# A change to a kernel

A Trainium2 kernel in Tile for eight cores. Each change is traced through the code before it is run; then its result is given, and at the end why.

## The inputs

From the reference program:

~~~python
D_MODEL = 1024
BATCH = 1
SEQ = 256
DEPTH = 1
RET_HEADS = 4
RET_QK_DIM = 64
RET_V_DIM = 128
RET_CHUNK = 128
RET_WIDTH = RET_HEADS * RET_V_DIM
MOBA_HEADS = 8
MOBA_HEAD_DIM = 64
MOBA_WIDTH = MOBA_HEADS * MOBA_HEAD_DIM
MOBA_BLOCK = 256
MOBA_TOPK = 3
MOBA_QBLOCK = 64
REL_BUCKETS = 32
REL_MAX_DIST = 128
D_FF = -(-8 * D_MODEL // (3 * 256)) * 256
MIX_WIDTH = RET_WIDTH + MOBA_WIDTH
IN_COLS = 2 * RET_HEADS * RET_QK_DIM + 2 * RET_WIDTH + 3 * MOBA_WIDTH
EPS = 1e-6
ROPE_BASE = 10000.0
kernel_name = "hybrid_retention_moba_sandwich_block"
_drawn_inputs = setup_float32
def setup_float32(seed: int = 0) -> dict:
    key = jax.random.key(0)
    ks = jax.random.split(key, 12)
    f32 = jnp.float32
    def w(k, shape, fan_in):
        return jax.random.normal(k, shape, f32) * fan_in ** -0.5
    def gain(k):
        return 1.0 + 0.02 * jax.random.normal(k, (DEPTH, D_MODEL), f32)
    return {
        "x": jax.random.normal(ks[0], (BATCH, SEQ, D_MODEL), f32),
        "w_in": w(ks[1], (DEPTH, D_MODEL, IN_COLS), D_MODEL),
        "w_out": w(ks[2], (DEPTH, MIX_WIDTH, D_MODEL), MIX_WIDTH),
        "pre_mix_norm": gain(ks[3]),
        "post_mix_norm": gain(ks[4]),
        "pre_ffn_norm": gain(ks[5]),
        "post_ffn_norm": gain(ks[6]),
        "rel_bias": 0.5 * jax.random.normal(ks[7], (REL_BUCKETS, MOBA_HEADS), f32),
        "w_gate": w(ks[8], (DEPTH, D_MODEL, D_FF), D_MODEL),
        "w_up": w(ks[9], (DEPTH, D_MODEL, D_FF), D_MODEL),
        "w_down": w(ks[10], (DEPTH, D_FF, D_MODEL), D_FF),
    }
def setup_float32(seed=0):
    import zlib
    import numpy as np
    out = dict(_drawn_inputs(seed))
    spreads = {}
    factors = {'post_mix_norm': 3.484, 'pre_ffn_norm': 3.235, 'post_ffn_norm': 4.753}
    for name, (base, spread) in spreads.items():
        noise = np.random.default_rng([zlib.crc32(name.encode()), seed]).standard_normal(out[name].shape)
        drawn = base * np.exp(spread * noise) if base else spread * noise
        out[name] = __import__('jax').numpy.asarray(drawn.astype(out[name].dtype))
    for name, factor in factors.items():
        out[name] = (out[name] * factor).astype(out[name].dtype)
    return out
def setup_inputs():
    return {k: jnp.asarray(v).astype(jnp.bfloat16) for k, v in setup_float32(0).items()}
~~~

## The kernel

This version passes the check below.

~~~python
import math
import numpy as np
import ml_dtypes
import concourse.bass as bass
from concourse import mybir
BF = mybir.dt.bfloat16
F32 = mybir.dt.float32
ACTF = mybir.ActivationFunctionType
ALU = mybir.AluOpType
AX = mybir.AxisListType
ENG = mybir.EngineType
EPS = 1e-6
def input_shard_spec():
    c8 = ("core_a", "core_b", "hbm")
    return {
        "w_gate": (None, None, c8),
        "w_up": (None, None, c8),
        "w_down": (None, c8, None),
    }
def _consts():
    bf = ml_dtypes.bfloat16
    p = np.arange(128)
    bsum = (p[:, None] % 32 == p[None, :] % 32).astype(np.float32) / 1024
    esel = np.zeros((128, 2, 32), np.float32)
    for t in range(2):
        esel[p, t, t * 16 + p % 16] = 1.0
    half = 32
    inv = 10000.0 ** (-np.arange(half, dtype=np.float64) / half)
    pos = np.arange(256, dtype=np.float64)
    ang = pos[None, :] * inv[:, None]
    c, s = np.cos(ang), np.sin(ang)
    cos = np.concatenate([c, c, c / 8, c / 8], 0)
    sin = np.concatenate([s, -s, s / 8, -s / 8], 0)
    lg = np.log1p(-np.exp(np.linspace(math.log(1 / 32), math.log(1 / 512), 4)))
    ret = np.zeros((4, 128, 512), np.float32)
    for h in range(4):
        dq = np.exp((pos - 128) * lg[h])
        d = np.concatenate([np.tile(dq, (64, 1)), np.tile(1.0 / dq, (64, 1))], 0)
        ret[h] = np.concatenate([cos * d, sin * d], 1)
    n = 255 - np.arange(384)
    nn = np.maximum(n, 0)
    nf = np.maximum(nn, 1).astype(np.float32)
    large = 16 + (np.log(nf / np.float32(16)) / np.float32(math.log(128 / 16)) * np.float32(16)).astype(np.int32)
    large = np.minimum(large, 31)
    buck = np.where(nn < 16, nn, large)
    hot = np.zeros((33, 384), np.float32)
    m = np.arange(384)
    hot[buck, m] = np.where(n >= 0, 1.0, 0.0)
    hot[32, m] = np.where(n >= 0, 0.0, -1e30)
    sel = np.zeros((128, 128), np.float32)
    sel[p // 32, p] = 1.0
    sel = sel[0:4]
    return (bsum, esel.reshape(128, 64).astype(bf), sel.astype(bf),
            ret.astype(bf), hot.astype(bf))
def kernel(tc, ins, outs):
    nc = tc.nc
    out = outs[0]
    names = ("bsum", "esel", "sel", "ret", "hot")
    C = {k: nc.inline_tensor(a, "c_" + k) for k, a in zip(names, _consts())}
    x = ins["x"][0]
    w_in = ins["w_in"][0]
    w_out = ins["w_out"][0]
    with (
        tc.sbuf_pool(name="sb", bufs=1) as sb,
        tc.tile_pool(name="ps", bufs=1, space=bass.MemoryType.PSUM) as psp,
        tc.manual_schedule(engines={ENG.PE, ENG.Activation, ENG.DVE, ENG.SP}),
    ):
        def S(name, shape, dt=BF):
            return sb.tile(shape, dt, name=name, tag=name)
        def P(name, bank, shape, dt=F32):
            return psp.tile(shape, dt, name=name, tag=f"bank{bank}")
        x_sb = S("x_sb", [128, 2, 1024])
        win = S("win", [128, 8, 384])
        ident = S("ident", [128, 128])
        anti = S("anti", [128, 128])
        bsum = S("bsum", [128, 128], F32)
        esel = S("esel", [128, 2, 32])
        sel = S("sel", [4, 128])
        g4 = S("g4", [4, 3, 256])
        rtab = S("rtab", [128, 512])
        swap = S("swap", [128, 128])
        mask = S("mask", [128, 128])
        hot = S("hot", [33, 384])
        rb = S("rb", [33, 2])
        g1r = S("g1r", [8, 128])
        wout = S("wout", [128, 8, 1024])
        wgu = S("wgu", [128, 2, 8, 352])
        wd = S("wd", [128, 3, 1024])
        xs = S("xs", [128, 256])
        gn = S("gn", [128, 3, 256])
        eps = S("eps", [128, 1], F32)
        ones = S("ones", [128, 128])
        identf = S("identf", [128, 128], F32)
        junk = S("junk", [128, 512])
        def act(out, in_, f, **k):
            return nc.scalar.activation(out, in_, f, **k)
        def rsqrt(dst, src, n, tmp):
            act(tmp, src, ACTF.Ln, scale=1.0 / n, bias=eps[0:src.shape[0], :])
            act(dst, tmp, ACTF.Exp, scale=-0.5)
        mm = nc.tensor.matmul
        jp = P("jp", 7, [128, 512])
        def warm(n, cols=256):
            for _ in range(n):
                mm(jp[:, 0:cols], lhsT=junk[:, 0:128], rhs=junk[:, 0:cols], start=True, stop=True)
        xv = x.rearrange("(t p) f -> p t f", p=128)
        wv = w_in.rearrange("(k p) c -> p k c", p=128)
        wo = w_out.rearrange("(r p) n -> p r n", p=128)
        nc.sync.dma_start(out=x_sb[:, 0, :], in_=xv[:, 0, :])
        nc.sync.dma_start(out=wout[:, 0, 0:512], in_=wo[:, 0, 0:512])
        nc.scalar.dma_start(out=x_sb[:, 1, :], in_=xv[:, 1, :])
        nc.scalar.dma_start(out=hot[:], in_=C["hot"][:, :])
        nc.scalar.preload_act_table_set("natural_log_exp_and_others")
        nc.scalar.dma_start(out=g1r[:], in_=ins["pre_mix_norm"].rearrange("o (k p) -> (o k) p", p=128))
        for dst, base, mult, step, cmpop in ((ident, 0, 1, -1, ALU.is_equal), (identf, 0, 1, -1, ALU.is_equal),
                                             (anti, -127, 1, 1, ALU.is_equal), (mask, 0, -1, 1, ALU.is_ge)):
            nc.gpsimd.memset(dst[:], 1.0)
            nc.gpsimd.affine_select(out=dst[:], in_=dst[:], compare_op=cmpop, fill=0.0, base=base,
                                    pattern=[[step, 128]], channel_multiplier=mult)
        nc.vector.memset(junk[:], 0.0)
        nc.vector.memset(rb[:], 1.0)
        nc.vector.memset(eps[:], EPS)
        nc.vector.memset(ones[:], 1.0)
        warm(6)
        sw4 = swap[:].rearrange("p (b s c) -> p b s c", b=2, s=2)
        id4 = ident[:].rearrange("p (b s c) -> p b s c", b=2, s=2)
        for i in range(2):
            nc.vector.tensor_copy(sw4[:, :, i, :], id4[:, :, 1 - i, :])
        pid = nc.partition_id()
        j4 = pid % 4
        nc.sync.dma_start(out=rb[0:32, :], in_=ins["rel_bias"][:, bass.ds(j4 * 2, 2)])
        mixT = S("mixT", [128, 8, 32])
        mf = mixT[:].rearrange("p s f -> p (s f)")
        def front(arm, mid=None):
            def N(s):
                return f"{s}_{arm}"
            ss = S(N("ss"), [128, 2], F32)
            sq = S(N("sq"), [128, 1024])
            lr = S(N("lr"), [128, 2], F32)
            r1 = S(N("r1"), [128, 2], F32)
            warm(5)
            xt = [P(N(f"xt{i}"), 4 + i, [128, 4, 256], BF) for i in range(2)]
            for t in range(2):
                act(sq[:], x_sb[:, t, :], ACTF.Square, accum_out=ss[:, t:t + 1])
                for k in range(8):
                    nc.tensor.transpose(xt[k // 4][:, k % 4, t * 128:t * 128 + 128],
                                        x_sb[:, t, k * 128:k * 128 + 128], ident[:])
                if t == 0:
                    g1p = P(N("g1p"), 6, [128, 8], BF)
                    nc.tensor.transpose(g1p[:], g1r[:], ident[0:8, 0:8])
                    g1 = S(N("g1"), [128, 8], F32)
                    nc.vector.tensor_copy(g1[:], g1p[:])
            if arm == 1:
                mid()
            rsqrt(r1[:], ss[:], 1024, lr[:])
            hT = S(N("hT"), [128, 8, 256])
            for k in range(8):
                nc.vector.tensor_scalar(hT[:, k, :], xt[k // 4][:, k % 4, :], g1[:, k:k + 1], None, ALU.mult)
            A = P(N("A"), 0, [128, 256])
            B = P(N("B"), 1, [128, 256])
            V = P(N("V"), 2, [128, 2, 128])
            rbp = P(N("rbp"), 3, [128, 256])
            rbc = S(N("rbc"), [128, 256], F32)
            oA, oB, oV = (0, 256, 128) if arm == 0 else (0, 128, 256)
            def pA(T, o, kk):
                for k in range(kk, kk + 4):
                    mm(T[:], lhsT=win[:, k, o:o + 128], rhs=hT[:, k, :], start=k == 0, stop=k == 7)
            def pV(kk):
                for k in range(kk, kk + 4):
                    for t in range(2):
                        mm(V[:, t, :], lhsT=hT[:, k, t * 128:t * 128 + 128], rhs=win[:, k, oV:oV + 128],
                           start=k == 0 and t == 0, stop=k == 7 and t == 1)
            def pR():
                for t in range(2):
                    rt = r1[:, t:t + 1]
                    mm(rbp[:, t * 128:t * 128 + 128],
                       lhsT=bass.AP(tensor=rt.tensor, offset=rt.offset, ap=[rt.ap[0], [0, 128]]),
                       rhs=identf[:], start=True, stop=True)
                act(rbc[:], rbp[:], ACTF.Copy)
            v = S(N("v"), [128, 2, 128])
            def vevac():
                for t in range(2):
                    act(v[:, t, :], V[:, t, :], ACTF.Copy, scale=r1[:, t:t + 1])
            pA(A, oA, 0)
            if arm == 0:
                pA(A, oA, 4)
                pR()
            else:
                pA(B, oB, 0)
                pR()
                pA(A, oA, 4)
                pA(B, oB, 4)
            return (A, B, V, rbc, v, vevac, r1, lambda: pA(B, oB, 0), lambda: pA(B, oB, 4),
                    lambda: pV(0), lambda: pV(4))
        with tc.If(pid < 4) as cmp:
            for kk in (0, 4):
                for eng, o, c in ((nc.scalar, 0, 0), (nc.sync, 64, 256)):
                    eng.dma_start(out=win[:, kk:kk + 4, o:o + 64],
                                  in_=wv[:, kk:kk + 4, bass.ds(j4 * 64 + c, 64)])
            nc.sync.dma_start(out=rtab[:], in_=C["ret"][bass.ds(j4, 1), :, :].rearrange("o p f -> (o p) f"))
            for o, c in ((128, 512), (256, 1024)):
                for kk in (0, 4):
                    nc.sync.dma_start(out=win[:, kk:kk + 4, o:o + 128],
                                      in_=wv[:, kk:kk + 4, bass.ds(j4 * 128 + c, 128)])
            A, B, V, rbc, v, vevac, r1, B0, B4, V0, V4 = front(0)
            ab = S("ab", [128, 2, 256])
            for i in range(2):
                nc.vector.tensor_tensor(ab[:, i, :], A[:], rtab[:, i * 256:i * 256 + 256], ALU.mult)
            V0()
            qk = [P(f"qk{i}", 4 + i, [64, 256]) for i in range(2)]
            for i in range(2):
                mm(qk[i][:], lhsT=ident[:, i * 64:i * 64 + 64], rhs=ab[:, 0, :], start=True, stop=False)
            for i in range(2):
                mm(qk[i][:], lhsT=swap[:, i * 64:i * 64 + 64], rhs=ab[:, 1, :], start=False, stop=True)
            V4()
            qs = S("qs", [64, 256])
            ks = S("ks", [64, 256])
            nc.vector.tensor_tensor(qs[:], qk[0][:], rbc[0:64, :], ALU.mult)
            act(ks[:], qk[1][:], ACTF.Copy)
            vevac()
            std = P("std", 6, [128, 2, 128])
            sto = P("sto", 3, [128, 128])
            mm(std[:, 0, :], lhsT=ks[:, 0:128], rhs=qs[:, 0:128], start=True, stop=False)
            mm(std[:, 1, :], lhsT=ks[:, 128:256], rhs=qs[:, 128:256], start=False, stop=True)
            mm(sto[:], lhsT=ks[:, 0:128], rhs=qs[:, 128:256], start=True, stop=True)
            B0()
            B4()
            sd = S("sd", [128, 2, 128])
            so = S("so", [128, 128])
            for t in range(2):
                nc.vector.scalar_tensor_tensor(sd[:, t, :], std[:, t, :], r1[:, t:t + 1], mask[:], ALU.mult, ALU.mult)
            act(so[:], sto[:], ACTF.Copy, scale=r1[:, 0:1])
            gr = S("gr", [128, 256], F32)
            nc.vector.tensor_tensor(gr[:], B[:], rbc[:], ALU.mult)
            eg = S("eg", [128, 256], F32)
            grc = S("grc", [128, 256], F32)
            nc.vector.tensor_scalar(grc[:], gr[:], -40.0, None, ALU.max)
            orp = P("orp", 0, [128, 256])
            mm(orp[:, 0:128], lhsT=v[:, 0, :], rhs=sd[:, 0, :], start=True, stop=False)
            mm(orp[:, 128:256], lhsT=v[:, 0, :], rhs=so[:], start=False, stop=False)
            mm(orp[:, 128:256], lhsT=v[:, 1, :], rhs=sd[:, 1, :], start=False, stop=True)
            osq = S("osq", [128, 256])
            act(osq[:], orp[:], ACTF.Square)
            act(eg[:], grc[:], ACTF.Exp, scale=-1.0)
            ssp = P("ssp", 1, [128, 256])
            mm(ssp[:], lhsT=ones[:], rhs=osq[:], start=True, stop=True)
            warm(6)
            og = S("og", [128, 256], F32)
            nc.vector.tensor_tensor(og[:], gr[:], orp[:], ALU.mult)
            nc.vector.tensor_scalar(eg[:], eg[:], 1.0, None, ALU.add)
            nc.vector.reciprocal(eg[:], eg[:])
            nc.vector.tensor_tensor(og[:], og[:], eg[:], ALU.mult)
            lro = S("lro", [128, 256], F32)
            rro = S("rro", [128, 256], F32)
            act(lro[:], ssp[:], ACTF.Ln, scale=1.0 / 128, bias=eps[:])
            act(rro[:], lro[:], ACTF.Exp, scale=-0.5)
            nc.vector.tensor_tensor(mf, og[:], rro[:], ALU.mult)
        with cmp.Else():
            for kk in (0, 4):
                for g in range(2):
                    nc.sync.dma_start(out=win[:, kk:kk + 4, 128 * g:128 * g + 128],
                                      in_=wv[:, kk:kk + 4, bass.ds(j4 * 128 + 1536 + 512 * g, 128)])
            def vload(kk):
                nc.sync.dma_start(out=win[:, kk:kk + 4, 256:384],
                                  in_=wv[:, kk:kk + 4, bass.ds(j4 * 128 + 2560, 128)])
            vload(0)
            bias = S("bias", [128, 2, 256])
            bv = S("bv", [2, 384])
            def mid():
                bvp = P("bvp", 6, [2, 384])
                mm(bvp[:], lhsT=rb[:], rhs=hot[:], start=True, stop=True)
                act(bv[:], bvp[:], ACTF.Copy)
                for h in range(2):
                    b = bv[h:h + 1, 0:256]
                    nc.sync.dma_start(out=bias[:, h, :], in_=bass.AP(
                        tensor=b.tensor, offset=b.offset, ap=[b.ap[0], [1, 128], [1, 256]]))
                vload(4)
            A, B, V, rbc, v, vevac, r1, B0, B4, V0, V4 = front(1, mid)
            V0()
            mq = S("mq", [128, 256])
            mk = S("mk", [128, 256])
            nc.vector.scalar_tensor_tensor(mq[:], A[:], 0.125, rbc[:], ALU.mult, ALU.mult)
            nc.vector.tensor_tensor(mk[:], B[:], rbc[:], ALU.mult)
            seg = [(h, t) for h in range(2) for t in range(2)]
            sc = [P(f"sc{i}", 3 + i, [128, 128 + 128 * t]) for i, (h, t) in enumerate(seg)]
            for i, (h, t) in enumerate(seg):
                mm(sc[i][:], lhsT=mq[64 * h:64 * h + 64, t * 128:t * 128 + 128],
                   rhs=mk[64 * h:64 * h + 64, 0:128 + 128 * t], start=True, stop=False)
            for i, (h, t) in enumerate(seg):
                mm(sc[i][:], lhsT=anti[:], rhs=bias[:, h, 128 - 128 * t:256], start=False, stop=True)
            V4()
            nmx = S("nmx", [128, 4], F32)
            sm = S("sm", [128, 4], F32)
            rs = S("rs", [128, 4], F32)
            pr = [S(f"pr{i}", [128, 128 + 128 * t]) for i, (h, t) in enumerate(seg)]
            pt = [S(f"pt{i}", [128, 128 + 128 * t]) for i, (h, t) in enumerate(seg)]
            ptp = [P(f"ptp{i}", (0, 1, 3, 4)[i], [128, 128 + 128 * t], BF) for i, (h, t) in enumerate(seg)]
            rsp = P("rsp", 5, [128, 256])
            rsb = S("rsb", [128, 256], F32)
            om = P("om", 6, [128, 256])
            for i in range(4):
                nc.vector.tensor_reduce(nmx[:, i:i + 1], sc[i][:], AX.X, ALU.max, negate=True)
                act(pr[i][:], sc[i][:], ACTF.Exp, bias=nmx[:, i:i + 1], accum_out=sm[:, i:i + 1])
            def trans(i):
                for o in range(0, 128 + 128 * (i % 2), 128):
                    nc.tensor.transpose(ptp[i][:, o:o + 128], pr[i][:, o:o + 128], ident[:])
            def omul(h):
                rows = slice(64 * h, 64 * h + 64)
                a, b = pt[2 * h], pt[2 * h + 1]
                mm(om[rows, 0:128], lhsT=v[:, 0, rows], rhs=a[:], start=True, stop=False)
                mm(om[rows, 128:256], lhsT=v[:, 0, rows], rhs=b[:, 0:128], start=False, stop=False)
                mm(om[rows, 128:256], lhsT=v[:, 1, rows], rhs=b[:, 128:256], start=False, stop=True)
            def ptc(i):
                nc.vector.tensor_copy(pt[i][:], ptp[i][:])
            for i in range(4):
                trans(i)
            ptc(0)
            for t in range(2):
                nc.vector.tensor_scalar(v[:, t, :], V[:, t, :], r1[:, t:t + 1], None, ALU.mult)
            ptc(1)
            ptc(2)
            nc.vector.reciprocal(rs[:], sm[:])
            ptc(3)
            omul(0)
            for t in range(2):
                for h in range(2):
                    rt = rs[:, 2 * h + t:2 * h + t + 1]
                    mm(rsp[64 * h:64 * h + 64, t * 128:t * 128 + 128],
                       lhsT=bass.AP(tensor=rt.tensor, offset=rt.offset, ap=[rt.ap[0], [0, 64]]),
                       rhs=identf[:], start=True, stop=True)
            act(rsb[:], rsp[:], ACTF.Copy)
            omul(1)
            nc.vector.tensor_tensor(mf, om[:], rsb[:], ALU.mult)
        nc.sync.dma_start(out=wout[:, 0, 512:1024], in_=wo[:, 0, 512:1024])
        for a, b in ((1, 2), (2, 4), (4, 6), (6, 7), (7, 8)):
            nc.sync.dma_start(out=wout[:, a:b, :], in_=wo[:, a:b, :])
        nc.sync.dma_start(out=bsum[:], in_=C["bsum"][:, :])
        nc.sync.dma_start(out=esel[:].rearrange("p t m -> p (t m)"), in_=C["esel"][:, :])
        for q in range(4):
            nc.gpsimd.dma_start(out=xs[32 * q:32 * q + 32, :],
                                in_=x[bass.ds(pid * 32, 32), 256 * q:256 * q + 256])
        nc.gpsimd.dma_start(out=sel[:], in_=C["sel"][:, :])
        for i, nm in enumerate(("post_mix_norm", "pre_ffn_norm", "post_ffn_norm")):
            nc.gpsimd.dma_start(out=g4[:, i, :], in_=ins[nm].rearrange("o (q f) -> (o q) f", q=4))
        def wgu_load(h):
            for i, nm in enumerate(("w_gate", "w_up")):
                nc.sync.dma_start(
                    out=wgu[:, i, h::2, :],
                    in_=ins[nm][0].rearrange("(k two p) c -> two p k c", p=128, two=2)[h])
        nc.vector.memset(wgu[0:1, :, 0, 0:1], 0.0)
        wgu_load(0)
        e1 = S("e1", [128, 8, 32])
        h2s = [S(f"h2s{h}", [128, 128]) for h in range(2)]
        E2 = ((0, 0, 1), (0, 1, 2), (0, 2, 4), (1, 0, 4))
        e2 = [S(f"e2_{i}", [128, 8, 32 * (b - a)]) for i, (h, a, b) in enumerate(E2)]
        W3 = (512, 256, 128, 128)
        fs = [S(f"fs{c}", [128, 2, w]) for c, w in enumerate(W3)]
        e3 = [S(f"e3_{c}", [128, 2, w]) for c, w in enumerate(W3)]
        fin = S("fin", [128, 256])
        e4 = S("e4", [128, 8, 256])
        st = S("st", [128, 2, 4], F32)
        ng = 2 + len(E2) + len(W3)
        with tc.collective(replica_groups=[list(range(8))],
                           shared_outs=[e1[:], *[e[:] for e in e2], *[e[:] for e in e3], e4[:]], sems=ng) as cc:
            inc = cc.remote_dma_broadcast_einops(e1[:], mixT[:], remote_sem=cc.sems[0],
                                                 rearrange="R p S f -> S p R f")
            cc.wait_inc(cc.sems[0], inc, acquire=[e1[:]])
            gnp = [P(f"gnp{i}", 5 + i, [128, 2 - i, 256]) for i in range(2)]
            for i in range(2):
                mm(gnp[i][:].rearrange("p a f -> p (a f)"), lhsT=sel[:],
                   rhs=g4[:, 2 * i:min(2 * i + 2, 3), :].rearrange("p a f -> p (a f)"), start=True, stop=True)
            act(gn[:, 0:2, :], gnp[0][:], ACTF.Copy)
            xsq = S("xsq", [128, 256])
            xsg = S("xsg", [128, 256])
            nc.vector.memset(st[:], 0.0)
            act(xsq[:], xs[:], ACTF.Square, accum_out=st[:, 0, 3:4])
            act(gn[:, 2:3, :], gnp[1][:], ACTF.Copy)
            nc.vector.tensor_tensor(xsg[:], xs[:], gn[:, 1, :], ALU.mult)
            nc.vector.tensor_scalar(st[:, 0, 3:4], st[:, 0, 3:4], 1.0 + 2.0 ** -18, 256 * EPS, ALU.mult, ALU.add)
            warm(7)
            mx = [P(f"mx{h}", 4 - h, [128, 128]) for h in range(2)]
            mg = [S(f"mg{h}", [128, 128], F32) for h in range(2)]
            j0 = [S(f"j0{h}", [128, 128]) for h in range(2)]
            j1 = [S(f"j1{h}", [128, 128]) for h in range(2)]
            j2 = [S(f"j2{h}", [128, 128]) for h in range(2)]
            for h in range(2):
                for r in range(8):
                    for q in range(4):
                        o = 256 * q + 128 * h
                        mm(mx[h][32 * q:32 * q + 32, :], lhsT=e1[:, r, :],
                           rhs=wout[:, r, o:o + 128], start=r == 0, stop=r == 7)
            sb4 = P("sb4", 5, [128, 4])
            for h in range(2):
                c = slice(128 * h, 128 * h + 128)
                nc.vector.tensor_tensor(mg[h][:], mx[h][:], gn[:, 0, c], ALU.mult)
                act(j0[h][:], mx[h][:], ACTF.Square, accum_out=st[:, h, 0:1])
                nc.vector.tensor_tensor_reduce(out=j1[h][:], in0=mg[h][:], in1=mg[h][:], scale=1.0, scalar=0.0,
                                               op0=ALU.mult, op1=ALU.add, accum_out=st[:, h, 2:3])
                nc.vector.tensor_tensor_reduce(out=j2[h][:], in0=mg[h][:], in1=xs[:, c], scale=2.0, scalar=0.0,
                                               op0=ALU.mult, op1=ALU.add, accum_out=st[:, h, 1:2])
                if h == 1:
                    warm(4)
                mm(sb4[:], lhsT=bsum[:], rhs=st[:, h, :], start=h == 0, stop=h == 1)
            mgg = S("mgg", [128, 256])
            for h in range(2):
                c = slice(128 * h, 128 * h + 128)
                nc.vector.tensor_tensor(mgg[:, c], mg[h][:], gn[:, 1, c], ALU.mult)
            ld = S("ld", [128, 1], F32)
            d = S("d", [128, 1], F32)
            rm = S("rm", [128, 1], F32)
            u1 = S("u1", [128, 4], F32)
            t1 = S("t1", [128, 1], F32)
            lf = S("lf", [128, 1], F32)
            rf = S("rf", [128, 1])
            x1 = S("x1", [128, 256], F32)
            x2 = S("x2", [128, 256])
            act(ld[:], sb4[:, 0:1], ACTF.Ln, bias=eps[:])
            nc.vector.tensor_copy(u1[:], sb4[:])
            act(d[:], ld[:], ACTF.Exp, scale=0.5)
            nc.vector.tensor_scalar(t1[:], u1[:, 3:4], d[:], u1[:, 1:2], ALU.mult, ALU.add)
            act(lf[:], t1[:], ACTF.Ln, scale=d[:], bias=u1[:, 2:3])
            act(rf[:], lf[:], ACTF.Exp, scale=-0.5)
            act(rm[:], ld[:], ACTF.Exp, scale=-0.5)
            warm(5)
            xT = P("xT", 6, [128, 2, 128], BF)
            xTs = S("xTs", [128, 2, 128])
            for h in range(2):
                c = slice(128 * h, 128 * h + 128)
                nc.vector.scalar_tensor_tensor(x2[:, c], xsg[:, c], d[:], mgg[:, c], ALU.mult, ALU.add)
                nc.tensor.transpose(xT[:, h, :], x2[:, c], ident[:])
            nc.vector.tensor_copy(xTs[:], xT[:])
            rfp = P("rfp", 3, [128, 128])
            ra = rf[:]
            mm(rfp[:], lhsT=bass.AP(tensor=ra.tensor, offset=ra.offset, ap=[ra.ap[0], [0, 128]]), rhs=ident[:],
               start=True, stop=True)
            for h in range(2):
                nc.vector.tensor_tensor(h2s[h][:], xTs[:, h, :], rfp[:], ALU.mult)
            nc.vector.memset(wgu[0:1, :, 1, 0:1], 0.0)
            for h in range(2):
                c = slice(128 * h, 128 * h + 128)
                nc.vector.scalar_tensor_tensor(x1[:, c], mg[h][:], rm[:], xs[:, c], ALU.mult, ALU.add)
            wgu_load(1)
            nc.sync.dma_start(out=wd[:, 0:2, :],
                              in_=ins["w_down"][0, 0:256, :].rearrange("(k p) c -> p k c", p=128))
            nc.sync.dma_start(out=wd[0:96, 2, :], in_=ins["w_down"][0, 256:352, :])
            for i, (h, a, b) in enumerate(E2):
                inc = cc.remote_dma_broadcast_einops(e2[i][:], h2s[h][:, 32 * a:32 * b], remote_sem=cc.sems[1 + i],
                                                     repeat="R p f -> S p R f")
                cc.wait_inc(cc.sems[1 + i], inc, acquire=[e2[i][:]])
            warm(8)
            ffs = ((0, 128), (128, 128), (256, 96))
            gu = [[P(f"gu{i}{f}", f * 2 + i, [128, 256]) for f in range(3)] for i in range(2)]
            def ffn(p, q, i, f):
                o, m = ffs[f]
                h, a, b = E2[p]
                mm(gu[i][f][0:m, :], lhsT=wgu[:, i, 2 * q + h, o:o + m],
                   rhs=e2[p][:, :, 32 * (q - a):32 * (q - a) + 32],
                   start=(h == 0 and q == 0), stop=(h == 1 and q == 3))
            for p in range(3):
                for q in range(*E2[p][1:]):
                    for f in range(3):
                        for i in range(2):
                            ffn(p, q, i, f)
            aT = []
            for f in range(3):
                for i in range(2):
                    for q in range(4):
                        ffn(3, q, i, f)
                m = ffs[f][1]
                sgf = S(f"sgf{f}", [128, 256], F32)
                act(sgf[0:m, :], gu[0][f][0:m, :], ACTF.Silu)
                a = S(f"aT{f}", [128, 2, 8, 16])
                nc.vector.tensor_tensor(a[0:m].rearrange("p t s a -> p s t a"),
                                        sgf[0:m, :].rearrange("p (s t a) -> p s t a", s=8, t=2),
                                        gu[1][f][0:m, :].rearrange("p (s t a) -> p s t a", s=8, t=2), ALU.mult)
                aT.append(a)
            nc.scalar.preload_act_table_set("natural_log_exp_and_others")
            c0 = 0
            bank = iter((6, 0, 1, 2, 3, 4, 5, 6))
            for c, w in enumerate(W3):
                fp = [P(f"fp{c}{t}", next(bank), [128, w]) for t in range(2)]
                def dn(t, f):
                    m = ffs[f][1]
                    mm(fp[t][:], lhsT=aT[f][0:m, t].rearrange("p s a -> p (s a)"),
                       rhs=wd[0:m, f, c0:c0 + w], start=f == 0, stop=f == 2)
                for t, f in ((0, 0), (0, 1), (1, 0), (1, 1), (0, 2), (1, 2)) if c == 0 else \
                        ((0, 0), (0, 1), (0, 2), (1, 0), (1, 1), (1, 2)):
                    dn(t, f)
                nc.vector.tensor_copy(fs[c][:, 0, :], fp[0][:])
                act(fs[c][:, 1, :], fp[1][:], ACTF.Copy)
                c0 += w
                sm3 = cc.sems[1 + len(E2) + c]
                inc = cc.remote_dma_broadcast_einops(e3[c][:], fs[c][:], remote_sem=sm3,
                                                     rearrange="R (S a) t f -> S (R a) t f", sizes={"a": 16})
                cc.wait_inc(sm3, inc, acquire=[e3[c][:]])
            warm(10)
            fo = P("fo", 0, [128, 256])
            for q, (c, o, w, d0) in enumerate(((0, 0, 256, 0), (0, 256, 256, 0), (1, 0, 256, 0), (2, 0, 128, 0),
                                               (3, 0, 128, 128))):
                q = min(q, 3)
                for t in range(2):
                    mm(fo[32 * q:32 * q + 32, d0:d0 + w], lhsT=esel[:, t, :], rhs=e3[c][:, t, o:o + w],
                       start=t == 0 and d0 == 0, stop=t == 1 and c != 2)
            fg = S("fg", [128, 256], F32)
            so4 = S("so4", [128, 1], F32)
            lo = S("lo", [128, 1], F32)
            ro = S("ro", [128, 1], F32)
            j3 = S("j3", [128, 256])
            act(j3[:], fo[:], ACTF.Square, accum_out=so4[:])
            nc.vector.tensor_tensor(fg[:], fo[:], gn[:, 2, :], ALU.mult)
            fb = P("fb", 1, [128, 1])
            mm(fb[:], lhsT=bsum[:], rhs=so4[:], start=True, stop=True)
            rsqrt(ro[:], fb[:], 1, lo[:])
            nc.vector.scalar_tensor_tensor(fin[:], fg[:], ro[:], x1[:], ALU.mult, ALU.add)
            inc = cc.remote_dma_broadcast_einops(e4[:], fin[:], remote_sem=cc.sems[ng - 1], repeat="R p f -> S p R f")
            cc.wait_inc(cc.sems[ng - 1], inc, acquire=[e4[:]])
        for q in range(4):
            nc.sync.dma_start(out=out[0].rearrange("(r t) (q f) -> q t r f", r=8, q=4)[q],
                              in_=e4[32 * q:32 * q + 32])
~~~

## The check

Each version is built for the chip and then run in the instruction-level simulator with its race detector on. The run must end, and the outputs must be finite and agree with the reference within bounds. A version can fail by a data race, a semaphore race, a deadlock, NaN or inf, wrong values, a read of memory that it has not written, or a refusal by the build. The simulator fills memory that was never written with NaN and refuses most reads of bytes that still belong to an earlier tile. Tile gives a tile its slot at its first write; tiles of one tag take their slots in the order in which the code first writes them, while other ready work may be reordered; a deadlock over slots is found when the kernel is built.

## Change 1, to the kernel above

~~~diff
--- before.py
+++ after.py
@@ -106,11 +106,11 @@
         wv = w_in.rearrange("(k p) c -> p k c", p=128)
         wo = w_out.rearrange("(r p) n -> p r n", p=128)
         nc.sync.dma_start(out=x_sb[:, 0, :], in_=xv[:, 0, :])
-        nc.sync.dma_start(out=wout[:, 0, 0:512], in_=wo[:, 0, 0:512])
         nc.scalar.dma_start(out=x_sb[:, 1, :], in_=xv[:, 1, :])
         nc.scalar.dma_start(out=hot[:], in_=C["hot"][:, :])
         nc.scalar.preload_act_table_set("natural_log_exp_and_others")
         nc.scalar.dma_start(out=g1r[:], in_=ins["pre_mix_norm"].rearrange("o (k p) -> (o k) p", p=128))
+        nc.scalar.dma_start(out=wout[:, 0, 0:512], in_=wo[:, 0, 0:512])
         for dst, base, mult, step, cmpop in ((ident, 0, 1, -1, ALU.is_equal), (identf, 0, 1, -1, ALU.is_equal),
                                              (anti, -127, 1, 1, ALU.is_equal), (mask, 0, -1, 1, ALU.is_ge)):
             nc.gpsimd.memset(dst[:], 1.0)
@@ -247,8 +247,7 @@
             og = S("og", [128, 256], F32)
             nc.vector.tensor_tensor(og[:], gr[:], orp[:], ALU.mult)
             nc.vector.tensor_scalar(eg[:], eg[:], 1.0, None, ALU.add)
-            nc.vector.reciprocal(eg[:], eg[:])
-            nc.vector.tensor_tensor(og[:], og[:], eg[:], ALU.mult)
+            nc.gpsimd.tensor_tensor(og[:], og[:], eg[:], ALU.divide)
             lro = S("lro", [128, 256], F32)
             rro = S("rro", [128, 256], F32)
             act(lro[:], ssp[:], ACTF.Ln, scale=1.0 / 128, bias=eps[:])
@@ -331,8 +330,10 @@
             omul(1)
             nc.vector.tensor_tensor(mf, om[:], rsb[:], ALU.mult)
         nc.sync.dma_start(out=wout[:, 0, 512:1024], in_=wo[:, 0, 512:1024])
-        for a, b in ((1, 2), (2, 4), (4, 6), (6, 7), (7, 8)):
+        for a, b in ((1, 2), (2, 4), (4, 6), (6, 7)):
             nc.sync.dma_start(out=wout[:, a:b, :], in_=wo[:, a:b, :])
+        nc.vector.memset(wout[0:1, 7, 0:1], 0.0)
+        nc.sync.dma_start(out=wout[:, 7:8, :], in_=wo[:, 7:8, :])
         nc.sync.dma_start(out=bsum[:], in_=C["bsum"][:, :])
         nc.sync.dma_start(out=esel[:].rearrange("p t m -> p (t m)"), in_=C["esel"][:, :])
         for q in range(4):
@@ -389,16 +390,19 @@
                         mm(mx[h][32 * q:32 * q + 32, :], lhsT=e1[:, r, :],
                            rhs=wout[:, r, o:o + 128], start=r == 0, stop=r == 7)
             sb4 = P("sb4", 5, [128, 4])
-            for h in range(2):
-                c = slice(128 * h, 128 * h + 128)
-                nc.vector.tensor_tensor(mg[h][:], mx[h][:], gn[:, 0, c], ALU.mult)
+            def stat(h, j, i, dst, scale):
+                nc.vector.tensor_tensor_reduce(out=dst[h][:], in0=mg[h][:], in1=i, scale=scale, scalar=0.0,
+                                               op0=ALU.mult, op1=ALU.add, accum_out=st[:, h, j:j + 1])
+            for h in range(2):
+                nc.vector.tensor_tensor(mg[h][:], mx[h][:], gn[:, 0, 128 * h:128 * h + 128], ALU.mult)
                 act(j0[h][:], mx[h][:], ACTF.Square, accum_out=st[:, h, 0:1])
-                nc.vector.tensor_tensor_reduce(out=j1[h][:], in0=mg[h][:], in1=mg[h][:], scale=1.0, scalar=0.0,
-                                               op0=ALU.mult, op1=ALU.add, accum_out=st[:, h, 2:3])
-                nc.vector.tensor_tensor_reduce(out=j2[h][:], in0=mg[h][:], in1=xs[:, c], scale=2.0, scalar=0.0,
-                                               op0=ALU.mult, op1=ALU.add, accum_out=st[:, h, 1:2])
-                if h == 1:
-                    warm(4)
+                if h == 0:
+                    stat(0, 2, mg[0][:], j1, 1.0)
+            stat(0, 1, xs[:, 0:128], j2, 2.0)
+            stat(1, 1, xs[:, 128:256], j2, 2.0)
+            act(j1[1][:], mg[1][:], ACTF.Square, accum_out=st[:, 1, 2:3])
+            warm(2)
+            for h in range(2):
                 mm(sb4[:], lhsT=bsum[:], rhs=st[:, h, :], start=h == 0, stop=h == 1)
             mgg = S("mgg", [128, 256])
             for h in range(2):
~~~

### Trace

1. The diff, hunk by hunk.
 - Prologue: the load of `wout[:, 0, 0:512]` leaves the sync queue and becomes the last of the early scalar DMAs.
 - Retention arm: the DVE `reciprocal(eg)` and multiply become one `nc.gpsimd.tensor_tensor(og, og, eg, ALU.divide)`. `og` and `eg` are F32 [128, 256] in SBUF.
 - After the branches: the `wout[:, 7:8, :]` load is split from the loop and follows a one-element DVE memset of `wout[0:1, 7, 0:1]`.
 - Statistics: a helper `stat` writes `st[:, h, j]`. For h=1, column 2 moves from DVE to `act(... Square ...)`. The warm count falls from 4 to 2, and the `sb4` matmuls get their own loop after all the statistics.

2. First hunk. Does another access meet the moved load? The destination is row-block 0, columns 0 to 511. The later sync load writes block 0, columns 512 to 1023, which are disjoint bytes. The first reader is `rhs=wout[:, r, o:o + 128]` at r=0, with o from 0 to 896. Offsets 0, 128, 256 and 384 depend on the scalar DMA, and 512 and above on the sync DMA. Both writers are traced before the reads, so Tile generates the matmul's waits on both. The Trainium skill's DMA page says completion is not FIFO per issuing engine, so the semaphore wait matters, not queue position. The shape and dtype match, and HWDGE is permitted from the Activation queue. The step closes on the dependency through `wout`.

3. Second hunk, operands. Is the Pool allowed to touch them? `og` comes from `S("og", [128, 256], F32)` and `eg` from the same helper, so both are SBUF. The PSUM operand `orp` is consumed by the preceding DVE multiply, not by the divide. The GPSIMD page forbids only PSUM access and gives elementwise `tensor_tensor` as slower but available. That page does not say whether divide is among the Pool's operations. No printed line restricts it, and all three operands share dtype and partitions.

4. Second hunk, values. The old result was gr·orp·(1/(1+e)); the new one is (gr·orp)/(1+e). `grc` is clamped at -40, so e is at most about 2.4e17 and the denominator is at least 1. No zero or infinite divisor arises. For gr = 0 the quotient is 0. The multiply by `rro` and the cast to bf16 in `mf` are unchanged, so rounding differences vanish in bf16.

5. Second hunk, order. DVE writes `og`, then `eg` by adding 1.0. The Pool reads both and writes `og` in place at the same addresses, elementwise. DVE then reads `og` in `tensor_tensor(mf, og[:], rro[:], ALU.mult)`. These are DVE to Pool and Pool to DVE dependencies on whole tiles. Pool is not in the `manual_schedule` engine set. Could its instruction then be placed out of order? Its position is still bound by read-after-write edges on `og` and `eg`, and the consumer by the edge on `og`. Its neighbours on Pool are the four constants' `affine_select` calls before the branch and the `xs` DMAs after it. Neither touches `og` or `eg`. The eight-core staleness warning concerns a Pool read of partitions written by another core; here the inputs come from DVE, and each core reads its own 16 partitions.

6. Second hunk, control flow. Pool now has work in the `If` arm and none in `Else`. Does a later wait depend on the arm taken? Tile schedules an `If` as a discrete unit, and the other engines already have differing counts in the two arms: ACT issues DMAs only in the first. Pool can evaluate `pid`, since `x[bass.ds(pid * 32, 32), ...]` is issued there. No wait cycle appears: ACT's `lro` and `rro` need `ssp`, not `og`.

7. Third hunk. The ranges are now (1,2), (2,4), (4,6), (6,7), then 7:8; all of blocks 1 to 7 are covered once. The memset writes one bf16 at partition 0, block 7, column 0. The DMA covers that element afterwards and waits for the memset through write-after-write tracking, so the zero cannot land last. The memset sits behind DVE's arm work, ending in `mf`. Can SP's wait form a cycle? DVE's arm work depends on SP loads of `win`, `rtab` or `bias`, all issued earlier on SP. The loads behind the wait, `bsum`, `esel`, `wgu` and `wd`, feed only post-branch work. No cycle. A 2-byte SBUF memset at an even address is aligned.

8. Fourth hunk, coverage. Original set: h=0 columns 0, 2, 1, and h=1 columns 0, 2, 1. New trips: h=0 gives `act` column 0 and `stat(0, 2, mg[0], j1, 1.0)`; h=1 gives column 0 only. Then come `stat(0, 1, xs[:, 0:128], j2, 2.0)`, `stat(1, 1, xs[:, 128:256], j2, 2.0)`, and the ACT square into column 2. All six are present. Argument order is (h, j, i, dst, scale): scale 1.0 goes with mg², and 2.0 with the cross term. The slices of `xs` match the old `c`. Column 3 keeps its memset and h=0 bias.

9. Fourth hunk, new ACT operation. `mg[1]` is F32 SBUF, written by DVE before `act` reads it; `j1[1]` is bf16 [128, 128]. Is its first writer now ACT only? Yes, since `stat` writes `j1` just for h=0, and nobody reads `j1`. `st[:, 1, 2:3]` is distinct from `st[:, 1, 1:2]`, which DVE writes concurrently: adjacent 4-byte words, disjoint bytes. Square with bias 0 and scale 1 gives the same sum as the old reduction. Square was already used under the same table set.

10. PSUM. `sb4` holds bank 5 after `gnp0`, whose readers `act(gn[:, 0:2, :], ...)` come earlier. The group is h=0 start, h=1 stop, with no matmul between on bank 5; `warm(2)` uses bank 7 only. `mx[1]` in bank 3 is read by DVE and ACT, and Tile's same-bank tracking serializes that pair. Both `sb4` matmuls follow every writer of `st` in program order, and each waits by edge on the writers of the `st[:, h, :]` it reads. Warm matmuls feed no result, so the smaller count costs nothing in value. `c` is reassigned in the `mgg` loop before use, so dropping it from the statistics loop leaves no undefined name.

11. Weighing. No race, cycle, unwritten read or changed value follows from any step. The riskiest new access is the Pool's in-place divide on `og` inside one arm, closed by the Tile edge to `nc.vector.tensor_tensor(mf, og[:], rro[:], ALU.mult)` and by SBUF-only F32 operands. The remaining doubt is the divide's acceptance on Pool, which no line contradicts. The forecast is that the version passes.

Verdict before the run: it passes the check (chance of passing: 81 in 100).

### Result

The version was refused by the build.

~~~text
AssertionError: tensor_tensor on nc.gpsimd: divide with in0 dt.float32, in1 dt.float32 and out dt.float32 has no Pool-engine datapath: with a floating-point out the Pool engine runs only pow, or add, subtract and mult on floating-point inputs (neuron-cc: NCC_IBIR766 "the Pool engine only supports pow/add/subtract/mult for float TensorTensor", or NCC_IXCG966 / NCC_IXCG083 when in0 is a 32- or 64-bit integer); use nc.vector.tensor_tensor
~~~

## Trying a fix

The message refuses a `tensor_tensor` on `nc.gpsimd` with divide, where in0, in1 and out are all float32. The change sets this off with `nc.gpsimd.tensor_tensor(og[:], og[:], eg[:], ALU.divide)` in the retention arm: `og` and `eg` are both allocated as F32 [128, 256]. For a floating-point output the Pool engine runs only pow, or add, subtract and mult on floating-point inputs, so this is an operation fault, not one of placement, order or value. A repair must form the quotient from accepted operations. Moving the whole divide to `nc.vector`, as the message suggests, would give up the Pool work that the change introduced. Restoring only the DVE `reciprocal` of `eg` and keeping the Pool instruction as a multiply retains it. No other printed line divides on Pool.

~~~diff
--- before.py
+++ after.py
@@ -248,5 +248,6 @@
             nc.vector.tensor_tensor(og[:], gr[:], orp[:], ALU.mult)
             nc.vector.tensor_scalar(eg[:], eg[:], 1.0, None, ALU.add)
-            nc.gpsimd.tensor_tensor(og[:], og[:], eg[:], ALU.divide)
+            nc.vector.reciprocal(eg[:], eg[:])
+            nc.gpsimd.tensor_tensor(og[:], og[:], eg[:], ALU.mult)
             lro = S("lro", [128, 256], F32)
             rro = S("rro", [128, 256], F32)
~~~

The multiply has floating-point inputs and output, which the message accepts on Pool, and the reciprocal is the passing version's own line. The values return to the original formula. Edges carry `eg` and `og` from DVE to Pool, then `og` back to DVE for `mf`; no engine waits in a circle. The build stopped before the simulator, so a fault in the moved loads or the statistics could still show, but their coverage and ordering hold when recounted. Chance of passing: 90 in 100.

The patched version passed the check.

The run confirms that the patched version builds and passes the check in the simulator; it was not run on a chip. The patch cures the fault: the Pool now issues an accepted float multiply. It gives up the single-instruction quotient, since `reciprocal` is back on DVE, and keeps the multiply on Pool and every other hunk. Those hunks passed together, and no run tested one of them alone.

## Why change 1 failed

The deciding rule comes from the build: an elementwise instruction is accepted per engine, ALU operation and dtypes together, and a float divide has no datapath on Pool. No schedule, value or memory state enters into it. Before the change the quotient was a `reciprocal` and an `ALU.mult`, both on DVE, so the Pool rule never applied to these lines.

On a chip. The build refuses this version, so no program exists and nothing reaches a chip.

The trace in hindsight. Step 3 went wrong. It raised the question whether divide is among the Pool's operations and then let it pass because "No printed line restricts it", closing on the absence of a rule. Step 11 repeated this as "The remaining doubt is the divide's acceptance on Pool, which no line contradicts". What the code did show was `ALU.divide` on `nc.gpsimd` with F32 `og` and `eg`; someone who knows the Pool's float operations would have stopped there.

A smaller point: step 4's claim that rounding differences "vanish in bf16" is too strong, because a small fp32 difference can still flip a bf16 rounding. Its bound of about 2.4e17 for exp(40) and its denominator of at least 1 are right.

To carry over. When an elementwise instruction is moved to `nc.gpsimd`, check the ALU operation together with the input and output dtypes, as well as the memory: by this message a `tensor_tensor` there with a floating-point output may be only pow, or add, subtract or mult on floating-point inputs.
